# A change to a kernel

A Trainium2 kernel in Tile. Each change is traced through the code before it is run; then its result is given, and at the end why.

## The inputs

From the reference program:

~~~python
D_MODEL = 1024
BATCH = 1
SEQ = 256
DEPTH = 2
D_MIX = D_MODEL
SB_WIDTH = D_MIX // 2
CONV_WIDTH = D_MIX - SB_WIDTH
SB_HEAD_DIM = 64
SB_HEADS = SB_WIDTH // SB_HEAD_DIM
CONV_K = 3
Q_BLOCK = 128
D_FF = 7 * D_MODEL // 2
N_EXPERTS = 8
TOP_K = 2
D_PLE = 256
N_DENSE = (DEPTH + 1) // 2
N_MOE = DEPTH // 2
D_IN_PROJ = 3 * SB_WIDTH + 3 * CONV_WIDTH
EPS = 1e-6
kernel_name = "hybrid_stickbreak_shortconv_moe_ple"
_drawn_inputs = setup_inputs
def setup_inputs(seed: int = 0) -> dict:
    key = jax.random.key(seed)
    ks = jax.random.split(key, 24)
    def nrm(k, shape, scale):
        return jax.random.normal(k, shape, jnp.float32) * scale
    def gain(k, shape):
        return 1.0 + 0.02 * jax.random.normal(k, shape, jnp.float32)
    return {
        "x": nrm(ks[0], (BATCH, SEQ, D_MODEL), 1.0),
        "p": nrm(ks[1], (DEPTH, BATCH, SEQ, D_PLE), 1.0),
        "mix_norm_g": gain(ks[2], (DEPTH, D_MODEL)),
        "w_in": nrm(ks[3], (DEPTH, D_MODEL, D_IN_PROJ), D_MODEL ** -0.5),
        "q_norm_g": gain(ks[4], (DEPTH, SB_HEAD_DIM)),
        "k_norm_g": gain(ks[5], (DEPTH, SB_HEAD_DIM)),
        "conv_w": nrm(ks[6], (DEPTH, CONV_K, CONV_WIDTH), CONV_K ** -0.5),
        "conv_b": nrm(ks[7], (DEPTH, CONV_WIDTH), 0.02),
        "attn_out_g": gain(ks[8], (DEPTH, SB_WIDTH)),
        "conv_out_g": gain(ks[9], (DEPTH, CONV_WIDTH)),
        "w_o": nrm(ks[10], (DEPTH, D_MIX, D_MODEL), D_MIX ** -0.5),
        "ffn_norm_g": gain(ks[11], (DEPTH, D_MODEL)),
        "dense_w1": nrm(ks[12], (N_DENSE, D_MODEL, D_FF), D_MODEL ** -0.5),
        "dense_w3": nrm(ks[13], (N_DENSE, D_MODEL, D_FF), D_MODEL ** -0.5),
        "dense_w2": nrm(ks[14], (N_DENSE, D_FF, D_MODEL), D_FF ** -0.5),
        "router_w": nrm(ks[15], (N_MOE, D_MODEL, N_EXPERTS), D_MODEL ** -0.5),
        "moe_w1": nrm(ks[16], (N_MOE, N_EXPERTS, D_MODEL, D_FF), D_MODEL ** -0.5),
        "moe_w3": nrm(ks[17], (N_MOE, N_EXPERTS, D_MODEL, D_FF), D_MODEL ** -0.5),
        "moe_w2": nrm(ks[18], (N_MOE, N_EXPERTS, D_FF, D_MODEL), D_FF ** -0.5),
        "ple_norm_g": gain(ks[19], (DEPTH, D_MODEL)),
        "ple_gate_w": nrm(ks[20], (DEPTH, D_MODEL, D_MODEL), D_MODEL ** -0.5),
        "ple_proj_w": nrm(ks[21], (DEPTH, D_PLE, D_MODEL), D_PLE ** -0.5),
    }
def setup_inputs(seed=0):
    import zlib
    import numpy as np
    out = dict(_drawn_inputs(seed))
    spreads = {}
    factors = {'q_norm_g': 3.925,
     'k_norm_g': 7.594,
     'attn_out_g': 2.98,
     'conv_out_g': 2.71,
     'ple_norm_g': 29.512,
     'ffn_norm_g': 3.111}
    for name, (base, spread) in spreads.items():
        noise = np.random.default_rng([zlib.crc32(name.encode()), seed]).standard_normal(out[name].shape)
        drawn = base * np.exp(spread * noise) if base else spread * noise
        out[name] = __import__('jax').numpy.asarray(drawn.astype(out[name].dtype))
    for name, factor in factors.items():
        out[name] = (out[name] * factor).astype(out[name].dtype)
    return out
~~~

## The kernel

This version passes the check below. Parts that the changes do not touch are left out, as marked.

~~~python
from contextlib import ExitStack
import concourse.bass as bass
import concourse.tile as tile
from concourse import mybir
from concourse._compat import with_exitstack
F32 = mybir.dt.float32
BF16 = mybir.dt.bfloat16
F32R = mybir.dt.float32r
I32 = mybir.dt.int32
AF = mybir.ActivationFunctionType
ALU = mybir.AluOpType
AX = mybir.AxisListType
PSUM = bass.MemoryType.PSUM
P = 128
D = 1024
S = 256
# ... lines 17 to 22 stand in the diff
PART = 1024
NPART = 5
LOADS = (9, 14)
EMB = 2
EPS = 1e-6
G_MIX, G_FFN, G_PLE = 0, 16, 32
G_ATT, G_CONV = 48, 56
C_W, C_B = 64, 88
G_Q, G_K = 96, 98
ROUTER = 100
NPAR = 164
C_ID, C_LT, C_IOTA, C_E = 0, 128, 256, 384
NCONST = 448
@with_exitstack
def trunk(ctx: ExitStack, tc: tile.TileContext, a, out):
# ... lines 38 to 41 left out
    rawp = pool("rawp", 14)
    wp = pool("wp", NPART)
    xp = pool("xp", 1)
    small = pool("small", 2)
    junkp = pool("junkp", 1)
    acc = pool("acc", 4, space=PSUM)
    mm = pool("mm", 2, space=PSUM)
    tp = pool("tp", 2, space=PSUM)
    tc.keep_in_program_order(nc.scalar.preload_act_table_set("natural_log_exp_and_others"))
    par = const.tile([P, NPAR], F32, name="par")
    nc.sync.dma_start(par, a["par"])
    cst = const.tile([P, NCONST], F32, name="cst")
    ident = cst[:, C_ID:C_ID + P]
    lt = cst[:, C_LT:C_LT + P]
    iota = cst[:, C_IOTA:C_IOTA + P]
    elow = cst[:, C_E:C_E + 64].rearrange("p (e f) -> p e f", f=NE)
    mhalf = const.tile([P, 8], F32, name="mhalf")
# ... lines 59 to 64 stand in the diff
    nc.vector.scalar_tensor_tensor(gqk, par[:, G_Q:G_Q + 2], 0.125, par[:, G_K:G_K + 2],
                                   op0=ALU.mult, op1=ALU.mult)
    h = [state.tile([P, D], F32, name=f"h{t}") for t in range(NT)]
    def load(src, w=2048, n=1):
        raw = rawp.tile([P, w], F32, tag="raw", name="raw")
        for i in range(n):
            cs = slice(i * w // n, (i + 1) * w // n)
            nc.sync.dma_start(raw[:, cs], src[:, cs])
        return raw
    def split(raw, w=PART, pieces=1, eng=nc.vector):
        wh = wp.tile([P, w], F32R, tag="wh", name="wh")
        wl = wp.tile([P, w], F32R, tag="wl", name="wl")
        n = w // pieces
        for i in range(pieces):
            cs = slice(i * n, (i + 1) * n)
            nc.scalar.copy(wh[:, cs], raw[:, cs])
            eng.tensor_sub(wl[:, cs], raw[:, cs], wh[:, cs].bitcast(F32))
        return wh, wl
# ... lines 83 to 85 left out
    for l in range(2):
        plan += [(a["w_in"][l, j, hf], 512 if j < 3 else S) for j in range(6) for hf in range(2)]
        plan += [(a["w_o"][l, n, i], 512) for i in range(2) for n in range(2)]
        for e in range(1 if l == 0 else NE):
            up = [a[n] if l == 0 else a[n][e] for n in (("d_w1", "d_w3") if l == 0 else ("m_w1", "m_w3"))]
            dn = a["d_w2"] if l == 0 else a["m_w2"][e]
            plan += [[(w[b, hf], 512) for w in up for hf in range(2)] + [(dn[b, hf], D) for hf in range(2)]
                     + (emb(l) if (l, e, b) in ((0, 0, NB - 2), (1, NE - 1, EMB - 1)) else [])
                     for b in range(NB)]
        plan += [(a["w_g"][l, n, hf], 512) for n in range(2) for hf in range(2)]
# ... lines 96 to 113 left out
    def loads(upto):
        for i in range(len(ready), min(upto, len(parts))):
            (src, n), c = parts[i]
            if i not in raws:
                w = src.shape[-1]
                raw = load(src, w, 2 if i < 4 else 1)
                for j in range(-(-w // PART)):
                    raws[i + j] = raw[:, j * PART:min(w, (j + 1) * PART)]
    def prepare(upto, eng=nc.vector):
        loads(upto)
        while len(ready) < min(upto, len(parts)):
            i = len(ready)
            n = parts[i][0][1]
            raw = raws.pop(i)
            ready.append([x.rearrange("p (k n) -> p k n", n=n) for x in split(raw, raw.shape[-1], pieces[0], eng)])
    def weights(src=None, n=None, once=False, keep=0):
        if src is not None:
            width = src.shape[-1]
            raw = load(src, width)
# ... lines 133 to 144 left out
        def at(k):
            c = k // kp
            if once and c not in seen:
                seen.add(c)
# ... lines 149 to 152 left out
    def mm3(ps, lh, ll, rh, rl, start, stop):
        nc.tensor.matmul(ps, ll, rh, start=start, stop=False)
        nc.tensor.matmul(ps, lh, rl, start=False, stop=False)
        nc.tensor.matmul(ps, lh, rh, start=False, stop=stop)
    def rstd(dst, ss, n):
        ms = small.tile(list(ss.shape), F32, tag="ms", name="ms")
        nc.vector.tensor_scalar(ms, ss, 1.0 / n, EPS, op0=ALU.mult, op1=ALU.add)
        nc.gpsimd.tensor_tensor(dst, ms, mhalf[:, 0:ss.shape[-1]], op=ALU.pow)
    class TokenRstd:
        def __init__(self, src=None):
            self.src = src or h
            self.ss = small.tile([P, 2, NT], F32, tag="ss", name="ss")
            self.r = None
        def part(self, n):
            for t in range(NT):
                junk = junkp.tile([P, 512], BF16, tag="junk", name="junk")
                nc.scalar.activation(junk, self.src[t][:, n * 512:(n + 1) * 512], AF.Square,
                                     accum_out=self.ss[:, n, t:t + 1])
        def done(self):
            nc.vector.tensor_add(self.ss[:, 0, :], self.ss[:, 0, :], self.ss[:, 1, :])
            self.r = small.tile([P, NT], F32, tag="r", name="r")
            rstd(self.r, self.ss[:, 0, :], D)
    def scaled_split(dh, dl, src, g):
# ... lines 176 to 183 stand in the diff
            self.h, self.l = x_tiles(raw)
            self.rs = TokenRstd(self.src)
        def step(self, k):
            pts = []
            for kk, (pl, tag) in enumerate(((tp, "t"), self.other)):
                pts.append(pl.tile([P, 512], F32, tag=tag, name="pt"))
                for t in range(NT):
                    nc.tensor.transpose(pts[kk][:, t * P:(t + 1) * P],
                                        self.src[t][:, (k + kk) * P:(k + kk + 1) * P], ident)
            for kk in range(2):
                scaled_split(self.h[:, k + kk, :], self.l[:, k + kk, :], pts[kk][:, 0:S],
                             par[:, self.g0 + k + kk:self.g0 + k + kk + 1])
        def rest(self):
            self.step(4)
            self.step(6)
# ... lines 199 to 201 left out
            self.rs.part(0)
            self.rs.part(1)
            self.rs.done()
    def run(chunks, between=()):
        between = dict(between)
        for i, c in enumerate(chunks):
            c()
            for f in between.get(i, ()):
                f()
    def gemm_tokens(xh, xl, k0s, pss, done, srcs=None, first=False, final=False):
        chunks = []
        held = {}
        def chunk(i, t, ks=range(4)):
            if t == 0 and 0 in ks:
                held[i] = weights(*((srcs[i], 512) if srcs is not None else ()))
            if i == 0 and t == 0 and 0 in ks:
                held["ps"] = pss()
            ts = slice(t * P, (t + 1) * P)
            for k in ks:
                kk = k0s[i] + k
                mm3(held["ps"][t], xh[:, kk, ts], xl[:, kk, ts], *held[i](k),
                    start=(i == 0 and k == 0), stop=(i == len(k0s) - 1 and k == 3))
            if i == len(k0s) - 1 and 3 in ks:
                done(t, held["ps"][t])
        def halves(i, t):
            if i == 0:
                held["c"] = [held["ps"][t], *pss(1)]
            for c in range(2):
                cs = slice(c * S, (c + 1) * S)
                ps = held["c"][c][:, 0:S]
                for k in range(4):
                    kk = k0s[i] + k
# ... lines 234 to 251 left out
    def mixer(l, xt, after):
        with tc.tile_pool(name="att", bufs=2) as ap, tc.tile_pool(name="att1", bufs=1) as a1:
            if l == 0:
                xh, xl = x_tiles()
                rs = TokenRstd()
                xsq = rawp.tile([P, KD, S], F32, tag="raw", name="xsq")
                raw = rawp.tile([P, 4, 512], F32, tag="raw", name="raw")
                xr = rawp.tile([P, KD, S], F32, tag="raw", name="xr")
                ready.extend([wp.tile([P, 2, 512], F32R, tag=n, name=n) for n in ("wh", "wl")] for _ in range(2))
# ... lines 261 to 265 left out
                for k in range(KD):
                    scaled_split(xh[:, k, :], xl[:, k, :], xr[:, k, :], par[:, G_MIX + k:G_MIX + k + 1])
                    if k < 4:
                        wh, wl = [x[:, k % 2, :] for x in ready[k // 2]]
# ... lines 270 to 275 left out
            else:
                xh, xl, rs = xt.h, xt.l, xt.rs
            qk = rawp.tile([P, 2, 4, S], F32, tag="raw", name="qk")
# ... lines 279 to 282 left out
                    t = rawp.tile([P, 2, 1024], F32, tag="raw", name="vg")
# ... lines 284 to 286 left out
            qn = rawp.tile([P, 2 * NT, 512], F32, tag="raw", name="qn")
            def tokens_in():
# ... lines 289 to 291 left out
                rs.r = small.tile([P, NT], F32, tag="r", name="r")
# ... lines 293 to 295 left out
                gt = rawp.tile([P, P], F32, tag="raw", name="gt")
# ... lines 297 to 302 left out
            def qkv_done(j):
                def done(t, ps):
                    rt = rs.r[:, t:t + 1]
                    if j == 2:
                        nc.scalar.activation(v_g()[0][:, t, :], ps, AF.Identity, scale=rt)
                        return
                    n = qn[:, j * NT + t, :]
                    nc.scalar.activation(n, ps, AF.Square, scale=rt)
                    s8 = small.tile([P, NH], F32, tag="s8", name="s8")
                    nc.vector.reduce_sum(s8, n.rearrange("p (a d) -> p a d", d=DH), axis=AX.X)
                    r8 = small.tile([P, NH], F32, tag="r8", name="r8")
                    rstd(r8, s8, DH)
                    nc.vector.tensor_scalar(r8, r8, rt, None, op0=ALU.mult)
                    nc.vector.tensor_mul(n.rearrange("p (a d) -> p a d", d=DH),
                                         ps.rearrange("p (a d) -> p a d", d=DH),
                                         r8.rearrange("p (a o) -> p a o", o=1).broadcast_to([P, NH, DH]))
                return done
            def head_T(j, t):
                def go():
                    pt = tp.tile([P, 512], F32, tag="t", name="pt")
# ... lines 323 to 356 left out
                z = acc.tile([P, 512], F32, tag="acc", name="z")
# ... lines 358 to 376 left out
                later = acc.tile([P, 512], F32, tag="acc", name="later")
# ... lines 378 to 401 left out
            def conv_chunk(j, c):
                if c % 2 == 0:
                    held["w"] = weights()
                ps = mm.tile([P, 512], F32, tag="mm", name="pu")
                ms = slice(c % 2 * P, (c % 2 + 1) * P)
                for k in range(KD):
                    wh, wl = held["w"](k)
# ... lines 409 to 467 left out
            def out_done(i, n):
                def done(t, ps):
                    def add():
                        hn = h[t][:, n * 512:(n + 1) * 512]
                        nc.vector.scalar_tensor_tensor(hn, ps, rm[i][:, t:t + 1], hn, op0=ALU.mult, op1=ALU.add)
                    if rm[i] is None:
                        wait.append(add)
                    else:
                        add()
                return done
            part = lambda i, n: gemm_tokens(mh, ml, (i * 4,), banks("po"), out_done(i, n))
# ... lines 479 to 490 left out
    def hidden_T(m, fp):
        pt = tp.tile([P, 512], F32, tag="t", name="pt")
        for c in range(4):
            nc.tensor.transpose(pt[:, c * P:(c + 1) * P], m[:, c * P:(c + 1) * P], ident)
        th = fp.tile([P, 4, P], F32R, tag="th", name="th")
        tl = fp.tile([P, 4, P], F32R, tag="tl", name="tl")
        pv = pt.rearrange("p (c q) -> p c q", q=P)
        nc.scalar.copy(th, pv)
        nc.vector.tensor_sub(tl, pv, th.bitcast(F32))
        return th, tl
    def dense(l, xt, fill, nxt):
        with tc.tile_pool(name="ffn", bufs=4) as fp:
            xh, xl = xt.h, xt.l
            accs = [[None] * 2 for _ in range(NT)]
            def down_part(b, hf, hts, w, n, t):
                if accs[t][n] is None:
                    accs[t][n] = acc.tile([P, 512], F32, tag="acc", name="y")
                th, tl = hts[t]
# ... lines 509 to 519 left out
            for b in range(NB):
# ... lines 521 to 525 left out
                def up_done(t, ps):
                    ms[t] = fp.tile([P, 512], F32, tag="m", name="m", bufs=2)
                    nc.vector.scalar_tensor_tensor(ms[t], ps, xt.rs.r[:, t:t + 1], ss[t],
                                                   op0=ALU.mult, op1=ALU.mult)
                c1 = gemm_tokens(xh, xl, (0, 4), banks("p1", mm, "mm"), gate_done)
                c3 = gemm_tokens(xh, xl, (0, 4), banks("p3", mm, "mm"), up_done)
# ... lines 532 to 534 left out
                elif b == 1:
                    between[0] = [lambda ms=first: prev.extend(hidden_T(ms[t], fp) for t in range(NT))]
                run(c1 + c3, between)
# ... lines 538 to 541 left out
                hts = [hidden_T(ms[0], fp)]
                down(b - 1, 1, prev)
                if b == NB - 1:
                    fill[0]()
                hts.append(hidden_T(ms[1], fp))
# ... lines 547 to 551 left out
            for n in range(2):
                for t in range(NT):
                    for hf in range(2):
                        down_part(NB - 1, hf, prev, w[hf], n, t)
                    if n == 1:
                        if x is None:
                            x = nxt()
                        x.step(t * 2)
                for t in range(NT):
                    hn = h[t][:, n * 512:(n + 1) * 512]
# ... lines 562 to 568 stand in the diff
                self.x[n] = rawp.tile([P, 2, NT, 512], F32R, tag="raw", name="hx")
        def part(self, n, t):
# ... lines 571 to 588 stand in the diff
                                 par[:, G_FFN + l * 8:G_FFN + l * 8 + 8]
                                 .rearrange("p (k o) -> p k o", o=1).broadcast_to([P, KD, NE]))
            self.bits = const.tile([P, 2, P], BF16, tag="bits", name="bits")
            nc.vector.tensor_copy(self.bits[:, 0, :], lt)
            nc.vector.tensor_copy(self.bits[:, 1, :], onesr.bitcast(F32))
        def half(self, n, t):
            pt = tp.tile([P, 4, P], F32, tag="t", name="pt")
            for k in range(4):
                nc.tensor.transpose(pt[:, k, :], h[t][:, (n * 4 + k) * P:(n * 4 + k + 1) * P], ident)
            ts = slice(t * P, (t + 1) * P)
            if t == 0:
                nc.scalar.copy(self.hT[:, n * 4:n * 4 + 4, ts], pt)
            else:
                nc.vector.tensor_copy(self.hT[:, n * 4:n * 4 + 4, ts], pt)
        def step(self, k):
            self.half(0, k // 2)
        def logits(self, n, t):
            for k in range(n * 4, n * 4 + 4):
                nc.tensor.matmul(self.lg[t][:, 0:NE], self.hT[:, k, t * P:(t + 1) * P], self.rg[:, k, :],
                                 start=(k == 0), stop=(k == KD - 1))
        def choose(self, mp, rp):
            self.mp, self.rp = mp, rp
            sh4 = [P, NT, NE, NE]
            lg = rp.tile([P, NT, NE], F32, tag="lg", name="lg")
            nc.scalar.copy(lg[:, 0, :], self.lg[0][:, 0:NE])
            nc.vector.tensor_copy(lg[:, 1, :], self.lg[1][:, 0:NE])
            own = lg.rearrange("p t (e o) -> p t e o", o=1).broadcast_to(sh4)
            oth = lg.rearrange("p t (o f) -> p t o f", o=1).broadcast_to(sh4)
            big = rp.tile(sh4, F32, tag="big", name="big")
            eq = rp.tile(sh4, F32, tag="eq", name="eq")
# ... lines 619 to 624 left out
            rank = rp.tile([P, NT, NE], F32, tag="rank", name="rank")
            nc.vector.reduce_sum(rank, big, axis=AX.X)
            sel = mp.tile([P, NT, NE], F32, tag="sel", name="sel")
            selb = rp.tile([P, NT, NE], BF16, tag="selb", name="selb")
            nc.vector.tensor_single_scalar(selb, rank, 1.5, op=ALU.is_lt)
            nc.vector.tensor_single_scalar(sel, rank, 1.5, op=ALU.is_lt)
            pp = tp.tile([P, 512], F32, tag="t", name="ppos")
            ltb, oneb = self.bits[:, 0, :], self.bits[:, 1, :]
            nc.tensor.matmul(pp[:, 0:8], ltb, selb[:, 0, :], start=True, stop=True)
            nc.tensor.matmul(pp[:, 8:16], ltb, selb[:, 1, :], start=True, stop=False)
            nc.tensor.matmul(pp[:, 8:16], oneb, selb[:, 0, :], start=False, stop=True)
            nc.tensor.matmul(pp[:, 16:24], oneb, selb[:, 0, :], start=True, stop=False)
            nc.tensor.matmul(pp[:, 16:24], oneb, selb[:, 1, :], start=False, stop=True)
            pos = mp.tile([P, NT, NE], F32, tag="pos", name="pos")
            nc.vector.tensor_copy(pos.rearrange("p t e -> p (t e)"), pp[:, 0:16])
            self.sel, self.pos, self.lgs, self.cnts = sel, pos, lg, pp
        def counts(self):
            cmax = self.rp.tile([P, 1], F32, tag="cmax", name="cmax")
# ... lines 643 to 653 stand in the diff
            gate = mp.tile([P, NT, NE], F32, tag="gate", name="gate")
            nc.vector.tensor_sub(gate, lg, bc(top))
            nc.scalar.activation(gate, gate, AF.Exp)
            nc.vector.tensor_mul(gate, gate, self.sel)
            den = rp.tile([P, NT], F32, tag="den", name="den")
            nc.vector.reduce_sum(den, gate, axis=AX.X)
            nc.vector.reciprocal(den, den)
            nc.vector.tensor_mul(gate, gate, bc(den))
            self.gate = gate
# ... lines 663 to 676 stand in the diff
                    pt = pl.tile([P, 512], F32, tag=tag, name="pg")
                pts.append(pt[:, 0:w] if apart else pt[:, kk * S:kk * S + w])
                i = 0
                for t in range(NT):
                    for src in self.parts.block(k + kk, t):
                        nc.tensor.matmul(pts[kk], src,
                                         self.sl[:, t, :, :].rearrange("p i s -> p (i s)"),
                                         start=(i == 0), stop=(i == 2 * NT - 1))
# ... lines 685 to 731 stand in the diff
                    mm3(ys[n], th[:, hf * 2 + c, :], tl[:, hf * 2 + c, :],
                        *[x[:, n * 512:(n + 1) * 512] for x in w(c)],
                        start=(b == 0 and hf == 0 and c == 0), stop=(b == NB - 1 and hf == 1 and c == 1))
        return [lambda: chunk(0), lambda: chunk(1)]
# ... lines 736 to 742 stand in the diff
    def combine(hin, hout, y, slT, gcol, n, pl=tp, tag="t", late=None):
        ns = slice(n * 512, (n + 1) * 512)
        for t in range(NT):
            pc = pl.tile([P, 512], F32, tag=tag, name="pc")
            nc.tensor.matmul(pc, slT[:, t * P:(t + 1) * P], y[1][:, ns], start=True, stop=False)
            nc.tensor.matmul(pc, slT[:, t * P:(t + 1) * P], y[0][:, ns], start=False, stop=True)
            add = (lambda t=t, pc=pc: nc.vector.scalar_tensor_tensor(
                hout[t][:, ns], pc, gcol(t), hin[t][:, ns], op0=ALU.mult, op1=ALU.add))
            if late is None:
                add()
            else:
                late.append(add)
# ... lines 755 to 760 stand in the diff
        def route(self):
            mp, rt = self.mp, self.rt
            n = len(ready)
            rt.logits(0, 0)
            rt.logits(0, 1)
            rt.rs.part(0)
            prepare(n + 1)
            rt.half(1, 0)
# ... lines 769 to 782 stand in the diff
            rt.gates()
            return g
        def main(self, first, fill):
            mp, rt = self.mp, self.rt
            col = lambda e: slice(e, e + 1)
            g = {0: first}
            sT = {}
            ys = {e: [] for e in range(NE)}
            yp = {e: [] for e in range(NE)}
            ht = None
            split = None
            def back(e, n, **where):
# ... lines 795 to 823 stand in the diff
                    if more:
                        if b == 4:
                            g[e // 2 + 1] = self.pair(e // 2 + 1, split)
                        elif b > 4:
                            g[e // 2 + 1].step((b - 5) * 4)
# ... lines 829 to 835 stand in the diff
                            for f in fill:
                                f()
# ... lines 838 to 843 stand in the diff
                for c in range(2):
                    mm3(ys[e][n], ht[0][:, hf * 2 + c, :], ht[1][:, hf * 2 + c, :],
                        *[x[:, n * 512:(n + 1) * 512] for x in w(c)], start=False, stop=(hf == 1 and c == 1))
            w = weights()
            down(w, 0, 0)
            down(w, 0, 1)
            w = weights()
            prepare(used[0] + 1)
            for n in range(2):
                down(w, 1, n)
                y_split(ys[e], yp[e], n)
            prepare(used[0] + 2, nc.gpsimd)
            late = []
            back(e, 0)
            back(e, 1, pl=acc, tag="acc", late=late)
# ... lines 859 to 887 stand in the diff
                st["pp"] = rawp.tile([P, NT, D], F32, tag="raw", name="pp")
# ... lines 889 to 895 stand in the diff
            nc.scalar.copy(st["pp"][:, t, ns], ps)
        return [lambda t=t, n=n: go(t, n) for t in range(NT) for n in range(2)], lambda: st["pp"]
    def gated_embedding(l, pp, xt, p2, nxt=None, src=None):
        def done(n):
            def f(t, ps, part=range(2)):
                for c in part:
                    cs = slice(n * 512 + c * S, n * 512 + (c + 1) * S)
                    sg = p2.tile([P, S], F32, tag="sm"[c], name="sg")
                    src_ = ps[c] if isinstance(ps, list) else ps[:, c * S:(c + 1) * S]
                    nc.scalar.activation(sg, src_, AF.Sigmoid, scale=xt.rs.r[:, t:t + 1])
                    nc.vector.tensor_mul(sg, sg, pp()[:, t, cs])
                    if l == 0:
                        nc.vector.tensor_add(h[t][:, cs], h[t][:, cs], sg)
                    else:
                        nc.vector.tensor_add(sg, sg, xt.src[t][:, cs])
                        nc.sync.dma_start(out[t][:, cs], sg)
            return f
        c = []
        for n in range(2):
            c += gemm_tokens(xt.h, xt.l, (0, 4), banks("pgate"), done(n),
# ... lines 916 to 918 left out
        if nxt is not None:
            def make():
                res["x"] = nxt()
                res["x"].step(0)
            between[6] = [make, lambda: res["x"].step(2)]
        run(c, between)
        return res.get("x")
    with tc.manual_schedule(engines={mybir.EngineType.PE}):
        ffn = mixer(0, None, lambda: Transposed(G_FFN, (acc, "acc")))
        prep, pp = embedding()
        xt = dense(0, ffn, prep, lambda: Transposed(G_PLE, raw=True))
# ... lines 930 to 939 stand in the diff
                xt = Transposed(G_PLE + 8, src=moe.out)
                xt.step(0)
                xt.step(2)
                for f in late:
                    f()
                gated_embedding(1, pp, xt, mp, None, src)
            with tc.manual_schedule(engines={mybir.EngineType.Activation, mybir.EngineType.DVE}):
                loads(len(ready) + 2 * LOADS[0])
                late = moe.main(moe.route(), prep)
# ... lines 949 to 955 stand in the diff
                last(pp, a["w_g"][1])
def _layout(inp):
    import numpy as np
    f = {k: np.asarray(v) for k, v in inp.items()}
    c = np.ascontiguousarray
    def rows(w, kb, nb):
        lead = w.shape[:-2]
# ... lines 963 to 967 left out
    def down(w):
        lead = w.shape[:-2]
        w = w.reshape(*lead, NB, 2, 2, P, D)
        i = len(lead)
        return c(w.transpose(*range(i), i, i + 1, i + 3, i + 2, i + 4).reshape(*lead, NB, 2, P, 2 * D))
# ... lines 973 to 975 left out
    par = np.empty((P, NPAR), np.float32)
    col = lambda g, n: g.reshape(2, n, P).transpose(2, 0, 1).reshape(P, 2 * n)
    par[:, G_MIX:G_MIX + 16] = col(f["mix_norm_g"], 8)
    par[:, G_FFN:G_FFN + 16] = col(f["ffn_norm_g"], 8)
    par[:, G_PLE:G_PLE + 16] = col(f["ple_norm_g"], 8)
    par[:, G_ATT:G_ATT + 8] = col(f["attn_out_g"], 4)
    par[:, G_CONV:G_CONV + 8] = col(f["conv_out_g"], 4)
    par[:, C_W:C_W + 24] = f["conv_w"].reshape(2, 3, 4, P).transpose(3, 0, 1, 2).reshape(P, 24)
    par[:, C_B:C_B + 8] = col(f["conv_b"], 4)
    par[:, G_Q:G_Q + 2] = np.concatenate([f["q_norm_g"], f["q_norm_g"]], 1).T
    par[:, G_K:G_K + 2] = np.concatenate([f["k_norm_g"], f["k_norm_g"]], 1).T
    par[:, ROUTER:ROUTER + 64] = f["router_w"][0].reshape(8, P, NE).transpose(1, 0, 2).reshape(P, 64)
# ... lines 988 to 1025 left out
~~~

## The check

Each version is built for the chip and then run in the instruction-level simulator with its race detector on. The run must end, and the outputs must be finite and agree with the reference within bounds. A version can fail by a data race, a semaphore race, a deadlock, NaN or inf, wrong values, a read of memory that it has not written, or a refusal by the build. The simulator fills memory that was never written with NaN and refuses most reads of bytes that still belong to an earlier tile. Tile gives a tile its slot at its first write; tiles of one tag take their slots in the order in which the code first writes them, while other ready work may be reordered; a deadlock over slots is found when the kernel is built.

## Change 1, to the kernel above

~~~diff
--- before.py
+++ after.py
@@ -17,6 +17,7 @@
 NT = S // P
 KD = D // P
 NE = 8
+CAP = 96
 NH = 8
 DH = 64
 NB = 7
@@ -59,6 +60,7 @@
     nc.vector.memset(mhalf, -0.5)
     gtr = const.tile([P, P], F32R, name="gtr")
     onesr = const.tile([P, P], F32R, name="onesr")
+    late_const = {}
     one1 = const.tile([P, 1], F32, name="one1")
     nc.vector.memset(one1, 1.0)
     gqk = const.tile([P, 2], F32, name="gqk")
@@ -176,8 +178,10 @@
         nc.scalar.activation(dh, src, AF.Identity, scale=g)
         nc.vector.scalar_tensor_tensor(dl, src, g, dh.bitcast(F32), op0=ALU.mult, op1=ALU.subtract)
     def x_tiles(raw=False):
-        return [rawp.tile([P, KD, S], F32R, tag="raw", name=n) if raw else xp.tile([P, KD, S], F32R, tag=n, name=n)
-                for n in ("xh", "xl")]
+        if raw:
+            return [rawp.tile([P, KD, S], F32R, tag="raw", name=n) for n in ("xh", "xl")]
+        x = xp.tile([P, 2, KD, S], F32R, tag="x", name="x")
+        return [x[:, 0], x[:, 1]]
     class Transposed:
         def __init__(self, g0, other=(mm, "mm"), raw=False, src=None):
             self.g0, self.other, self.src = g0, other, src or h
@@ -562,7 +566,8 @@
                     nc.vector.tensor_add(hn, hn, accs[t][n])
             return x
     class Parts:
-        def __init__(self):
+        def __init__(self, r):
+            self.r = r
             self.x = {}
         def half(self, n):
             if n not in self.x:
@@ -571,18 +576,17 @@
             self.half(n)
             hh, hl = self.x[n][:, 0, t, :], self.x[n][:, 1, t, :]
             hn = h[t][:, n * 512:(n + 1) * 512]
-            nc.scalar.copy(hh, hn)
-            nc.vector.tensor_sub(hl, hn, hh.bitcast(F32))
+            scaled_split(hh, hl, hn, self.r()[:, t:t + 1])
         def block(self, k, t):
             return [self.x[k // 4][:, i, t, k % 4 * P:(k % 4 + 1) * P] for i in (1, 0)]
     class Route:
         def __init__(self, l):
             self.l = l
             self.rs = TokenRstd()
-            self.split = Parts()
+            self.split = Parts(lambda: self.r)
             self.split.half(0)
             self.split.half(1)
-            self.hT = xp.tile([P, KD, S], F32, tag="xh", name="hT")
+            self.hT = xp.tile([P, KD, S], F32, tag="x", name="hT")
             self.lg = [mm.tile([P, 512], F32, tag="mm", name="plg") for _ in range(NT)]
             self.rg = const.tile([P, KD, NE], F32, tag="rg", name="rg")
             nc.vector.tensor_mul(self.rg, par[:, ROUTER:ROUTER + 64].rearrange("p (k e) -> p k e", e=NE),
@@ -643,11 +647,13 @@
             nc.vector.reduce_max(cmax, self.cnts[:, 16:24], axis=AX.X)
             self.cnt = self.mp.tile([P, 1], I32, tag="cnt", name="cnt")
             nc.vector.tensor_copy(self.cnt, cmax)
+        def factors(self, mp):
+            self.rs.done()
+            self.r = mp.tile([P, NT], F32, tag="rk", name="rk")
+            nc.vector.tensor_copy(self.r, self.rs.r)
         def gates(self):
-            mp, rp, r, lg = self.mp, self.rp, self.rs.r, self.lgs
+            mp, rp, r, lg = self.mp, self.rp, self.r, self.lgs
             bc = lambda c: c.rearrange("p (t o) -> p t o", o=1).broadcast_to([P, NT, NE])
-            self.r = mp.tile([P, NT], F32, tag="rk", name="rk")
-            nc.vector.tensor_copy(self.r, r)
             nc.vector.tensor_mul(lg, lg, bc(r))
             top = rp.tile([P, NT], F32, tag="top", name="top")
             nc.vector.reduce_max(top, lg, axis=AX.X)
@@ -663,14 +669,20 @@
     class Gather:
         def __init__(self, rt, pos, es, mp, parts, raw):
             self.rt, self.n, self.mp, self.parts = rt, len(es), mp, parts
-            self.sl = mp.tile([P, NT, self.n, P], F32R, tag="sl", name="sl")
+            self.sl = mp.tile([P, NT, self.n, CAP], F32R, tag="sl", name="sl")
             for t in range(NT):
                 for i, e in enumerate(es):
-                    nc.vector.tensor_scalar(self.sl[:, t, i, :], iota, pos[:, t, e], rt.sel[:, t, e],
+                    nc.vector.tensor_scalar(self.sl[:, t, i, :], iota[:, 0:CAP], pos[:, t, e], rt.sel[:, t, e],
                                             op0=ALU.is_equal, op1=ALU.mult)
-            self.h, self.l = x_tiles(raw)
+            if raw:
+                self.halves = [rawp.tile([P, 4, self.n, 2, CAP], F32R, tag="raw", name="xg") for _ in range(2)]
+            else:
+                x = xp.tile([P, 2, 4, self.n, 2, CAP], F32R, tag="x", name="xg")
+                self.halves = [x[:, 0], x[:, 1]]
+        def x(self, k, i):
+            return self.halves[k // 4][:, k % 4, i]
         def step(self, k, pl=tp, tag="t", apart=False):
-            w = self.n * P
+            w = self.n * CAP
             pts = []
             for kk in range(2):
                 if apart or not pts:
@@ -685,47 +697,62 @@
                         i += 1
             for kk in range(2):
                 gc = G_FFN + self.rt.l * 8 + k + kk
-                scaled_split(self.h[:, k + kk, 0:w], self.l[:, k + kk, 0:w], pts[kk],
-                             par[:, gc:gc + 1])
+                x = self.halves[k // 4][:, (k + kk) % 4]
+                scaled_split(x[:, :, 0, :], x[:, :, 1, :],
+                             pts[kk].rearrange("p (i s) -> p i s", s=CAP), par[:, gc:gc + 1])
         def slots(self, i):
             pt = tp.tile([P, 512], F32, tag="t", name="psl")
-            sl = [self.sl[:, t, i, :].bitcast(F32) for t in range(NT)]
             for t in range(NT):
-                nc.tensor.transpose(pt[:, t * P:(t + 1) * P], sl[t], ident)
-            for t in range(NT):
-                nc.tensor.matmul(pt[:, S:S + 1], sl[t], self.rt.r[:, t:t + 1], start=(t == 0), stop=(t == NT - 1))
-            slT = self.mp.tile([P, S], F32R, tag="slT", name="slT")
-            rk = self.mp.tile([P, 1], F32, tag="rslot", name="rslot")
-            nc.scalar.copy(rk, pt[:, S:S + 1])
-            nc.scalar.copy(slT, pt[:, 0:S])
-            return slT, rk
-    def expert_up(ws, b, g, i, rk, fp):
-        ts = slice(i * P, (i + 1) * P)
+                nc.tensor.transpose(pt[0:CAP, t * P:(t + 1) * P], self.sl[:, t, i, :].bitcast(F32), ident)
+            slT = self.mp.tile([CAP, S], F32R, tag="slT", name="slT")
+            nc.scalar.copy(slT, pt[0:CAP, 0:S])
+            return slT
+    def expert_up(ws, b, x, fp):
         st = {}
         def chunk(j, hf):
             if hf == 0:
-                st[j] = mm.tile([P, 512], F32, tag="mm", name="pe")
+                st[j] = [acc.tile([P, 512], F32, tag="acc", name="pe") for _ in range(2)]
             w = weights(ws[j](b, hf), 512) if ws else weights(once=True)
             for k in range(4):
                 kk = hf * 4 + k
-                mm3(st[j], g.h[:, kk, ts], g.l[:, kk, ts], *w(k),
-                    start=(kk == 0), stop=(kk == KD - 1))
+                wh, wl = w(k)
+                xk = x(kk)
+                for q in range(4):
+                    ps = st[j][q // 2]
+                    o = q % 2 * CAP
+                    qs = slice(q * P, (q + 1) * P)
+                    nc.tensor.matmul(ps[:, o:o + CAP], wl[:, qs], xk[:, 0, :], start=(kk == 0 and q % 2 == 0),
+                                     stop=False, skip_group_check=True)
+                    nc.tensor.matmul(ps[:, 0:4 * CAP].rearrange("p (a s) -> p a s", a=2)[:, :, o:o + CAP],
+                                     wh[:, qs], xk, start=False, stop=False, skip_group_check=True)
             if hf == 1:
-                if j == 0:
-                    st["s"] = fp.tile([P, 512], F32, tag="s", name="s")
-                    nc.scalar.activation(st["s"], st[0], AF.Silu, scale=rk())
-                else:
-                    st["m"] = fp.tile([P, 512], F32, tag="m", name="m")
-                    nc.vector.scalar_tensor_tensor(st["m"], st[1], rk(), st["s"], op0=ALU.mult, op1=ALU.mult)
-        return [lambda j=j, hf=hf: chunk(j, hf) for j in range(2) for hf in range(2)], st
+                st["lo", j] = fp.tile([P, 2, 2 * CAP], F32R, tag="lo", name="lo")
+                for i in range(2):
+                    nc.scalar.copy(st["lo", j][:, i, :], st[j][i][:, 2 * CAP:4 * CAP])
+        def fold(j):
+            for i in range(2):
+                nc.tensor.matmul(st[j][i][:, 0:2 * CAP], late_const["identr"], st["lo", j][:, i, :], start=False, stop=True,
+                                 skip_group_check=True)
+            if j == 0:
+                st["s"] = fp.tile([P, 2, 2 * CAP], F32, tag="s", name="s")
+                for i in range(2):
+                    nc.scalar.activation(st["s"][:, i, :], st[0][i][:, 0:2 * CAP], AF.Silu)
+                return
+            m = fp.tile([P, 4, CAP], F32, tag="m", name="m")
+            mf = m.rearrange("p q s -> p (q s)")
+            for i in range(2):
+                nc.vector.tensor_mul(mf[:, i * 2 * CAP:(i + 1) * 2 * CAP], st[1][i][:, 0:2 * CAP], st["s"][:, i, :])
+            th = fp.tile([P, 4, CAP], F32R, tag="th", name="th")
+            tl = fp.tile([P, 4, CAP], F32R, tag="tl", name="tl")
+            nc.scalar.copy(th, m)
+            nc.vector.tensor_sub(tl, m, th.bitcast(F32))
+            st["t"] = (th, tl)
+        return [lambda j=j, hf=hf: chunk(j, hf) for j in range(2) for hf in range(2)], fold, st
     def expert_down(w2, b, ht, ys):
-        st = []
         def chunk(hf):
-            if hf == 0:
-                st.extend(ht())
             if b == 0 and hf == 0:
-                ys.extend(acc.tile([P, 512], F32, tag="acc", name="y") for _ in range(2))
-            th, tl = st
+                ys.extend(mm.tile([P, 512], F32, tag="mm", name="y")[0:CAP, :] for _ in range(2))
+            th, tl = ht
             w = weights(w2(b, hf), D) if w2 else weights(once=True)
             for c in range(2):
                 for n in range(2):
@@ -736,7 +763,7 @@
     def y_split(ys, y, n):
         if not y:
             t = rawp.tile([P, 2, D], F32R, tag="raw", name="y")
-            y.extend((t[:, 0], t[:, 1]))
+            y.extend((t[0:CAP, 0], t[0:CAP, 1]))
         ns = slice(n * 512, (n + 1) * 512)
         nc.scalar.copy(y[0][:, ns], ys[n])
         nc.vector.tensor_sub(y[1][:, ns], ys[n], y[0][:, ns].bitcast(F32))
@@ -755,6 +782,8 @@
     class Moe:
         def __init__(self, rt, m1, mp):
             self.rt, self.m1, self.mp, self.out = rt, m1, mp, None
+            late_const["identr"] = m1.tile([P, P], F32R, tag="identr", name="identr")
+            nc.gpsimd.tensor_copy(late_const["identr"], ident)
         def pair(self, p, parts):
             return Gather(self.rt, self.rt.pos, [slice(e, e + 1) for e in (2 * p, 2 * p + 1)], self.mp,
                           parts, p % 2 == 1)
@@ -769,14 +798,16 @@
             rt.half(1, 1)
             rt.logits(1, 0)
             rt.logits(1, 1)
+            rt.rs.part(1)
+            rt.factors(self.m1)
+            rt.split.part(0, 0)
+            rt.split.part(0, 1)
+            rt.choose(self.m1, self.m1)
+            g = self.pair(0, rt.split)
             rt.split.part(1, 0)
             rt.split.part(1, 1)
             loads(n + 2 * LOADS[1])
-            rt.choose(self.m1, self.m1)
-            g = self.pair(0, rt.split)
             rt.counts()
-            rt.rs.part(1)
-            rt.rs.done()
             prepare(n + 2)
             for i, k in enumerate(range(0, KD, 2)):
                 g.step(k, *((acc, "acc") if i % 2 else (tp, "t")), apart=True)
@@ -795,29 +826,29 @@
                 if self.out is None:
                     t = rawp.tile([P, NT, D], F32, tag="raw", name="hout")
                     self.out = [t[:, 0], t[:, 1]]
-                combine(self.out if e else h, self.out, yp[e], sT[e][0], lambda t: rt.gate[:, t, col(e)], n, **where)
+                combine(self.out if e else h, self.out, yp[e], sT[e], lambda t: rt.gate[:, t, col(e)], n, **where)
             for e in range(NE):
+                xg = lambda k, e=e: g[e // 2].x(k, e % 2)
                 for b in range(NB):
-                    up, st = expert_up(None, b, g[e // 2], e % 2, lambda: sT[e][1], mp)
+                    up, fold, st = expert_up(None, b, xg, mp)
                     pe_, pb = (e, b - 1) if b else (e - 1, NB - 1)
-                    dn = expert_down(None, pb, lambda: ht, ys[pe_]) if pe_ >= 0 else ()
+                    dn = expert_down(None, pb, ht, ys[pe_]) if pe_ >= 0 else ()
                     up[0]()
                     more = e % 2 == 1 and e < NE - 1
                     if more and b == 4:
-                        split = Parts()
+                        split = Parts(lambda: rt.r)
                         split.part(0, 0)
                         split.part(0, 1)
                     if more and b == 5:
                         split.part(1, 0)
                         split.part(1, 1)
-                    if (e, b) == (0, 1):
-                        ht = hidden_T(ht, mp)
                     if b == 0:
                         sT[e] = g[e // 2].slots(e % 2)
                     up[1]()
                     if b == 1 and e:
                         back(e - 1, 0)
                     up[2]()
+                    fold(0)
                     if b == 1 and e:
                         back(e - 1, 1)
                     up[3]()
@@ -829,7 +860,7 @@
                             g[e // 2 + 1].step((b - 5) * 4 + 2)
                     if dn:
                         dn[0]()
-                    ht = hidden_T(st["m"], mp) if dn else st["m"]
+                    fold(1)
                     if dn:
                         dn[1]()
                         if (e, b) == (NE - 1, EMB):
@@ -838,6 +869,7 @@
                         if pb == NB - 1:
                             y_split(ys[pe_], yp[pe_], 0)
                             y_split(ys[pe_], yp[pe_], 1)
+                    ht = st["t"]
             e = NE - 1
             ahead[0] = 1
             def down(w, hf, n):
@@ -859,29 +891,32 @@
             return late
         def over(self):
             rt, mp = self.rt, self.mp
-            pos2 = self.m1.tile([P, NT, NE], F32, tag="pos2", name="pos2")
-            nc.vector.tensor_single_scalar(pos2, rt.pos, float(-P), op=ALU.add)
-            split = Parts()
+            split = Parts(lambda: rt.r)
             for n in range(2):
                 for t in range(NT):
                     split.part(n, t)
-            with tc.For_i(0, NE, 1) as e:
-                ce = bass.ds(e, 1)
-                g = Gather(rt, pos2, [ce], mp, split, False)
-                for k in range(0, KD, 2):
-                    g.step(k)
-                slT, rk = g.slots(0)
-                ys, y = [], []
-                w = lambda name: (lambda b, hf: a[name][ce, b, hf].rearrange("o p n -> (o p) n"))
-                for b in range(NB):
-                    up, st = expert_up([w("m_w1"), w("m_w3")], b, g, 0, lambda: rk, mp)
-                    run(up)
-                    ht = hidden_T(st["m"], mp)
-                    run(expert_down(w("m_w2"), b, lambda: ht, ys))
-                for n in range(2):
-                    y_split(ys, y, n)
-                    combine(self.out, self.out, y, slT, lambda t: rt.gate[:, t, ce], n)
-    def embedding(srcs=None):
+            for past in range(CAP, S, CAP):
+                pos2 = self.m1.tile([P, NT, NE], F32, tag="pos2", name="pos2")
+                nc.vector.tensor_single_scalar(pos2, rt.pos, float(-past), op=ALU.add)
+                with tc.For_i(0, NE, 1) as e:
+                    ce = bass.ds(e, 1)
+                    g = Gather(rt, pos2, [ce], mp, split, False)
+                    for k in range(0, KD, 2):
+                        g.step(k)
+                    slT = g.slots(0)
+                    ys, y = [], []
+                    w = lambda name: (lambda b, hf: a[name][ce, b, hf].rearrange("o p n -> (o p) n"))
+                    for b in range(NB):
+                        up, fold, st = expert_up([w("m_w1"), w("m_w3")], b, lambda k: g.x(k, 0), mp)
+                        run(up[0:2])
+                        fold(0)
+                        run(up[2:4])
+                        fold(1)
+                        run(expert_down(w("m_w2"), b, st["t"], ys))
+                    for n in range(2):
+                        y_split(ys, y, n)
+                        combine(self.out, self.out, y, slT, lambda t: rt.gate[:, t, ce], n)
+    def embedding(srcs=None, where=(mm, "mm")):
         st = {}
         def go(t, n):
             if not st:
@@ -889,7 +924,7 @@
                 st["p"], st["w"] = [weights(*x) for x in srcs] if srcs else (weights(), weights(keep=1))
             ts = slice(t * P, (t + 1) * P)
             ns = slice(n * 512, (n + 1) * 512)
-            ps = mm.tile([P, 512], F32, tag="mm", name="ppp")
+            ps = where[0].tile([P, 512], F32, tag=where[1], name="ppp")
             for k in range(2):
                 mm3(ps, *[x[:, ts] for x in st["p"](k)], *[x[:, ns] for x in st["w"](k)],
                     start=(k == 0), stop=(k == 1))
@@ -930,10 +965,8 @@
         with tc.tile_pool(name="ple2", bufs=2) as p2:
             mix = gated_embedding(0, pp, xt, p2, lambda: Transposed(G_MIX + 8))
         rt = mixer(1, mix, lambda: Route(1))
-        rt.split.part(0, 0)
-        rt.split.part(0, 1)
         with tc.tile_pool(name="moe1", bufs=1) as m1, tc.tile_pool(name="moe2", bufs=2) as mp:
-            prep, pp = embedding()
+            prep, pp = embedding(where=(tp, "t"))
             moe = Moe(rt, m1, mp)
             pieces[0] = 1
             def last(pp, src=None, late=()):
@@ -949,7 +982,7 @@
                 ahead[0] = 3
                 last(pp, late=late)
             n = nc.values_load(rt.cnt[0:1, 0:1], min_val=0, max_val=S)
-            with tc.If(n > P):
+            with tc.If(n > CAP):
                 moe.over()
                 prep, pp = embedding(emb(1))
                 run(prep)
~~~

### Trace

1. Hunks in order.
- `CAP = 96` and the dict `late_const` are added.
- `x_tiles`: one `xp` tile of tag "x", [P,2,8,256], replaces "xh" and "xl".
- `Parts` takes `r` and scales by it.
- `Route`: `hT` moves to tag "x".
- `factors` splits off from `gates` and writes `rk`.
- `Gather`: `sl` is CAP wide, `xg` is [P,4,n,2,CAP] per half.
- `slots` writes PSUM partitions 0:96 and drops `rslot`.
- `expert_up`: weights become stationary, two `acc` tiles per j, tag "lo", a new `fold`.
- `expert_down`: `ys` moves from `acc` to `mm`, rows 0:96.
- `y_split` uses rows 0:96.
- `Moe.__init__`: `identr` is written on GpSimd.
- `route` and `main` are reordered, and `hidden_T` leaves the expert loop.
- `over` loops `past` over 96 and 192.
- The second `embedding` moves to `tp`, and the If tests `n > CAP`.

2. Written-bits in `expert_up`: does one start per bank suffice? The Trainium skill, "PSUM — Partial Sum Buffer", states that a first matmul clears the bits of the whole bank on the quadrants written, and that a matmul without the flag overwrites where the bit is clear. Here M is 128, so all four quadrants are cleared. Bank `st[j][0]`:
- kk=0, q=0: the `wl` matmul with start writes 0:96. The `wh` matmul views 0:384 as two rows of 192 and writes 0:96 (adds) and 192:288 (clear, overwrites).
- kk=0, q=1: o=96. `wl` overwrites 96:192. `wh` adds there and overwrites 288:384.
- q=2 starts `st[j][1]` in the same way.
- kk=1..7, across both hf: no start, and every column adds.
The groups use disjoint columns, and only the first matmul in the bank has start. That is the idiom the page gives as working. Matmuls write PSUM in issue order, and PE is under `manual_schedule`.

3. Arithmetic. Columns 0:192 hold wl·xh + wh·xh, and columns 192:384 hold wh·xl, since `xk` is [P,2,96] with hi first. `lo[:, i, :]` copies 192:384. `fold` adds `identr`ᵀ·lo onto 0:192 with the bits still set, because ScalarE reads leave them alone. `lo` is rounded to F32R, an error on a term that is already a residual. `s` and `mf` index (i, q%2, slot), which equals q·96+slot, so `th[:, hf*2+c, :]` is hidden block q as a [128,96] stationary operand, giving 96 output partitions as in `ys`. The `tensor_mul` has one PSUM input. The token factor now enters in `Parts`, once, and `Silu` and the product drop `rk()`. The gather is linear in x, so the scale reaches both w1 and w3.

4. Can `acc` (4 slots) deadlock? Trip (0,0): up[0] takes two slots for j=0, and up[2] takes two for j=1. fold(0) ends with `Silu`, which frees j=0. fold(1) frees j=1. Trip (0,1): up[0] waits on fold(0) of the earlier trip, and up[2] on its fold(1), both earlier in PE order. `ys` has left `acc`. After the last trip, `back(e, 1, pl=acc)` needs two slots and all four are free. The `pg` tiles of `route` are consumed before `main`.

5. `mm` (2 slots). The `plg` pair is freed by the copies in `choose`. `ys[0]` is first written in `dn[0]` at (0,1). At (e,0), dn[0] and dn[1] finish expert e−1 and `y_split` reads both tiles. `ys[e]` is first written at (e,1), after that. The `ppp` tiles at (7,2) would meet a full `mm`, and `where=(tp, "t")` closes this. In `last`, `Transposed.step` takes `mm` after the final `y_split`. In `over` each trip frees `ys` by `y_split`. No cycle forms.

6. Tags of `mp` (2 slots). "th": tile b is written in fold(1), between dn[0] and dn[1], which read tile b−1. Two tiles are live, and tile b−2 was last read in the previous trip. `ht` is now passed by value when `dn` is built, and `ht = st["t"]` at the end of the trip supplies it. At (0,0) `dn` is empty, so `None` is never unpacked. "lo": lo0 is read in fold(0), and lo1 in fold(1). "slT": `sT[e-1]` is read at (e,1), and `sT[e+1]` is written at (e+1,0). On ScalarE the order is lo0 copy, Silu, lo1 copy, th copy, and each waits only on earlier PE or DVE work.

7. Tag "x" (1 slot): does a new tile wait on a later reader?
- `Transposed(G_MIX + 8)` is written while `gated_embedding` reads the raw tiles of `G_PLE`, and the FFN tile is finished.
- `hT` follows the in-projection. The merged tag makes it wait for both halves, which have the same readers.
- Pair 0 writes `xg` after `logits(1, 1)`, the last reader of `hT`.
- Pair 2 is written at (3,5), and pair 0 was last read at (1,6).
- The final `Transposed` follows up[3] of (7,6), which reads raw pair 3.
Sizes: `xg` is 2·4·2·2·96·4 = 12288 B within 16384 B. A raw half is 6144 B within 8192 B.

8. Gather steps. `pt[:, kk*S:kk*S+w]` with w=192 covers 0:192 and 256:448. The second start comes after the first group has ended, so the data stays. For k=2, `halves[0][:, 2..3]` is written, and for k=4, `halves[1][:, 0..1]`, which matches `x(k, i)`. In `over`, n=1 and w=96.

9. First writes. `rk` is written in `factors`, after `rs.part(0)` and `rs.part(1)`, before `split.part(0, 0)` evaluates `self.r()`. `gates` reads it later. All four `split.part` calls precede `g.step`. `identr` is written in `Moe.__init__`, before any fold, SBUF to SBUF on GpSimd. `combine` reads `slT` [96,256] and `y` rows 0:96, both written in full. Empty slots gather zeros, so Silu(0)·0 stays finite. The raw tiles of `Parts` were already requested in `Route.__init__`, and the order of raw first writes shifts only against `loads`, whose planning lines are left out.

10. Overflow. The mean load is 256·2/8 = 64 per expert, and `cmax` may exceed 96. Then `over` covers positions 96..191 and 192..287, which reaches 255. Each pass adds its tokens once into `self.out`. Tokens outside a window have zero columns in `slT`, so `combine` adds zero. `pos2` in `m1` (1 slot) is rewritten after the first loop has ended. The two dynamic loops are sequential.

11. SBUF growth per partition. Added: "lo" 2·1536 and `identr` 512. Shrunk: "s", "m", "th", "tl" and "sl" each drop from 2048 to 1536 over two slots, 5120 B in all. The net change is negative.

12. Legality. New forms are a strided two-row PSUM output, an F32R moving operand of 96 or 192 columns, 96-column stationary operands, and a transpose onto 96 partitions. The output stays inside one bank (384 ≤ 512 columns) and starts at partition 0. The PSUM page gives strided outputs a speed cost and sets bits only on the columns addressed. On float32r column limits the Trainium skill does not say, so a refusal cannot be derived from the printed lines. The transpose of fp32 writes each element in place.

13. Weighing. No certain fault is traced. The riskiest new access is the start-less first write to columns 96:192 and 192:384 of each `pe` bank, closed by `start=(kk == 0 and q % 2 == 0)`, which clears the bank once before those writes. The residual risks, in the order met, are a build refusal of a new operand form, a slot cycle in `rawp` through lines left out, and a tolerance miss. The forecast is a pass.

Verdict before the run: it passes the check (chance of passing: 66 in 100).

### Result

The version passed the check. It also gave the right result on a Trainium2 chip.

## Why change 1 passed

A near version deadlocked:

~~~text
DeadlockException: Deadlock detected!
Tile hx_4696 (needed by I-4847, InstActivation from kernel.py::178) is waiting for a slot of tag 'raw' of pool 'rawp' (bufs=14); all of that tag's slots are held by raw_4772, raw_4774, raw_4776, raw_4778, raw_4780, raw_4782, raw_4784, raw_4786, raw_4788, raw_4837, raw_4839, raw_4841, raw_4843, raw_4845.
If the tiles on a line above must be live at the same time, raise bufs= for their tag or give some of them another tag.
  line 1055, in kernel: with tile.TileContext(nc) as tc:
~~~

From that version to this one:

~~~diff
--- before.py
+++ after.py
@@ -801,5 +801,4 @@
             rt.rs.part(1)
             rt.factors(self.m1)
-            loads(n + 2 * LOADS[1])
             rt.split.part(0, 0)
             rt.split.part(0, 1)
@@ -808,4 +807,5 @@
             rt.split.part(1, 0)
             rt.split.part(1, 1)
+            loads(n + 2 * LOADS[1])
             rt.counts()
             prepare(n + 2)
~~~

The tight place is tag "raw": `rawp = pool("rawp", 14)` and `LOADS = (9, 14)`. A 2048-wide load fills two parts of `PART = 1024`. So `loads(len(ready) + 2 * LOADS[0])` takes 9 tiles, and `loads(n + 2 * LOADS[1])` adds 5. The message lists exactly these: 9 tiles from raw_4772 to raw_4788 and 5 from raw_4837 to raw_4845.

The deciding rule is stated with the check: a slot comes at the first write, and tiles of one tag are first written in code order. `half()` in `Route.__init__` therefore reserves nothing. The change moves `rt.split.part(0, 0)` into `route`, behind `rt.factors`.

The near version put the second `loads` before that first write, so hx_4696 found all 14 slots held and I-4847, the activation of `scaled_split`, waited. `prepare(n + 1)` had split only one part, which left all of these loads held. The `nc.scalar.copy` of a second half, without which no load's tile is released, comes only in `main` and likely stands behind I-4847 under `manual_schedule` for Activation and DVE. The message does not name that edge.

This version keeps `loads(n + 2 * LOADS[1])` after `rt.split.part(1, 1)`. Both `hx` tiles are seated beside the 9 loads, which makes 11 slots. The late loads that find no slot wait on `g.step`, which does not need them. The kernel before the change also wrote both `hx` tiles before that call.

The trace in hindsight. Steps 2 to 7 closed the risks of the PSUM pools `acc` and `mm` and of the slots of `mp` and tag "x", and their numbers recount correctly. The risk that stopped the near version was never counted. Step 13 names "a slot cycle in `rawp`" as a risk, but its "through lines left out" is false: `pool("rawp", 14)`, `LOADS`, `loads` and its calls are printed, giving 9 + 5 loads plus 2 `hx` tiles, 16 for 14 slots. Step 9 set the matter aside on left-out lines, and its request in `Route.__init__` gives no slot. Step 12 is wrong that the Trainium skill says nothing on float32r column limits: its page "TensorE: Matmul & The Clock Gate" gives a maximum of 512 moving columns for all dtypes, which 96 and 192 keep. The build settles step 12's operand doubts, and the chip run supports step 2's single start per bank. No message shows whether `over` of step 10 executed.

To carry over. When a change moves a tile's first write later, past prefetch loads of the same tag, count the live tiles of that tag at that write against `bufs`. Check also that whatever frees a slot does not stand behind that write on an engine held in program order.
